# A change to a kernel

A Trainium2 kernel in raw Bass. Each change is traced through the code before it is run; then its result is given, and at the end why.

## The inputs

From the reference program:

~~~python
D_MODEL = 1024
BATCH = 1
SEQ = 256
DEPTH = 1
DEC_BATCH = 1
DEC_SEQ = 1024
PAST_LEN = 512
GRID_W = 64
D_CONV = 512
CONV_WIDTH = 31
N_HEADS_NA = 8
HEAD_DIM = 64
D_ATTN = N_HEADS_NA * HEAD_DIM
NA_ROWS_MAX = 8
NA_COLS = 16
N_EXPERTS = 16
D_EXPERT = 2048
EC_CAPACITY = 2
N_MOD = 6
EPS = 1e-6
D_IN = 2 * D_CONV + 3 * D_ATTN + 2 * D_MODEL
kernel_name = "hybrid_conformer_natten_ec_diffusion_step"
_drawn_inputs = setup_inputs
def setup_inputs(seed: int = 0) -> dict:
    key = jax.random.key(seed)
    ks = jax.random.split(key, 24)
    def nrm(k, shape, scale):
        return jax.random.normal(k, shape, jnp.float32) * scale
    L = DEPTH
    return {
        'x_prompt': nrm(ks[0], (BATCH, SEQ, D_MODEL), 1.0),
        'x_sample': nrm(ks[1], (DEC_BATCH, DEC_SEQ, D_MODEL), 1.0),
        'cache_ctx_k': nrm(ks[2], (DEC_BATCH, L, PAST_LEN, N_HEADS_NA, HEAD_DIM), 1.0),
        'cache_ctx_v': nrm(ks[3], (DEC_BATCH, L, PAST_LEN, N_HEADS_NA, HEAD_DIM), 1.0),
        'c': nrm(ks[4], (DEC_BATCH, D_MODEL), 1.0),
        'c_ctx': nrm(ks[5], (D_MODEL,), 1.0),
        'w_ada': nrm(ks[6], (L, D_MODEL, N_MOD * D_MODEL), 0.5 * D_MODEL ** -0.5),
        'b_ada': nrm(ks[7], (L, N_MOD * D_MODEL), 0.02),
        'norm1_g': 1.0 + nrm(ks[8], (L, D_MODEL), 0.02),
        'w_in': nrm(ks[9], (L, D_MODEL, D_IN), D_MODEL ** -0.5),
        'conv_dw_w': nrm(ks[10], (L, CONV_WIDTH, D_CONV), CONV_WIDTH ** -0.5),
        'conv_dw_b': nrm(ks[11], (L, D_CONV), 0.02),
        'conv_ln_g': 1.0 + nrm(ks[12], (L, D_CONV), 0.02),
        'conv_ln_b': nrm(ks[13], (L, D_CONV), 0.02),
        'w_conv_pw': nrm(ks[14], (L, D_CONV, D_MODEL), D_CONV ** -0.5),
        'na_rpb': nrm(ks[15], (L, N_HEADS_NA, 2 * NA_ROWS_MAX - 1, 2 * NA_COLS - 1), 0.1),
        'w_attn_o': nrm(ks[16], (L, D_ATTN, D_MODEL), D_ATTN ** -0.5),
        'w_out': nrm(ks[17], (L, D_MODEL, D_MODEL), D_MODEL ** -0.5),
        'norm2_g': 1.0 + nrm(ks[18], (L, D_MODEL), 0.02),
        'w_router': nrm(ks[19], (L, D_MODEL, N_EXPERTS), D_MODEL ** -0.5),
        'w_gate_e': nrm(ks[20], (L, N_EXPERTS, D_MODEL, D_EXPERT), D_MODEL ** -0.5),
        'w_up_e': nrm(ks[21], (L, N_EXPERTS, D_MODEL, D_EXPERT), D_MODEL ** -0.5),
        'w_down_e': nrm(ks[22], (L, N_EXPERTS, D_EXPERT, D_MODEL), D_EXPERT ** -0.5),
        'final_g': 1.0 + nrm(ks[23], (D_MODEL,), 0.02),
    }
def setup_inputs(seed=0):
    import zlib
    import numpy as np
    out = dict(_drawn_inputs(seed))
    spreads = {}
    factors = {'cache_ctx_k': 6.553,
     'cache_ctx_v': 5.582,
     'norm1_g': 3.104,
     'conv_dw_b': 8.0,
     'conv_ln_g': 8.0,
     'conv_ln_b': 8.0,
     'na_rpb': 174.183,
     'norm2_g': 7.209,
     'final_g': 23.729}
    for name, (base, spread) in spreads.items():
        noise = np.random.default_rng([zlib.crc32(name.encode()), seed]).standard_normal(out[name].shape)
        drawn = base * np.exp(spread * noise) if base else spread * noise
        out[name] = __import__('jax').numpy.asarray(drawn.astype(out[name].dtype))
    for name, factor in factors.items():
        out[name] = (out[name] * factor).astype(out[name].dtype)
    return out
~~~

## The kernel

This version passes the check below. Parts that the changes do not touch are left out, as marked.

~~~python
from contextlib import ExitStack
import numpy as np
import concourse.bass as bass
from concourse import mybir
ALU = mybir.AluOpType
ACT = mybir.ActivationFunctionType
F32 = mybir.dt.float32
F32R = mybir.dt.float32r
U32 = mybir.dt.uint32
AX_X = mybir.AxisListType.X
ds = bass.ds
P = 128
D = 1024
KD = D // P
TS, TP = 1024, 256
T = TS + TP
NT = T // P
GRID_W = 64
ROWS = TS // GRID_W
PAST = 512
DC = 512
KC = DC // P
TAPS = 31
PAD = TAPS // 2
DH = 64
HEADS = 8
# ... lines 27 to 32 left out
MASKED = -1e30
RPB_R, RPB_C = 15, 31
SLOTS = 14
# ... lines 36 to 40 left out
PAIRS = []
# ... lines 42 to 45 left out
def window_masks():
# ... lines 47 to 49 left out
    col = np.where((kc >= start) & (kc < start + 16), 0.0, MASKED).astype(np.float32)
# ... lines 51 to 54 left out
def backbone(nc, A, O):
    ctx = ExitStack()
    with ctx:
        def sem(name):
            return ctx.enter_context(nc.semaphore(name))
        arena_at = -(-nc.sbuf_base // 32) * 32
        arena = ctx.enter_context(nc.sbuf_tensor("arena", [P, 53120], F32))
        def at(off, *dims):
            n = int(np.prod(dims))
            v = arena[:, off:off + n]
            if len(dims) == 1:
                return v
            names = "abcd"[:len(dims)]
            return v.rearrange(f"p ({' '.join(names)}) -> p {' '.join(names)}",
                               **{k: d for k, d in zip(names, dims)})
        def rounded_at(name, off, *dims):
            v = nc.alloc_sbuf_tensor_at(name, [P, int(np.prod(dims))], F32R, offset=arena_at + 4 * off)
            return v[:, :].rearrange("p (a b) -> p a b", a=dims[0])
# ... lines 73 to 79 stand in the diff
        hT = at(HT, KD, T)
        conv = at(CONV, KC, CONV_W)
        glu = at(GLU, KC, GLU_W)
        qT = at(Q, KC, T)
        kT = at(K, KC, T)
        vtok = at(V, NT, DC)
        xin = at(K, NT, D)
        ws = [at(R + 2048 * i, KD, 256) for i in range(4)]
        sg = at(R + 8192, 2, 512)
        sq = [at(R + 7168, KC, 512), at(R + 2048, KC, 512)]
        rs = at(GLU + 2944, T)
        bias = [[(at(GLU + 2944 * i + 1472 * h, SLOTS, GRID_W), at(GLU + 2944 * i + 1472 * h + 896, 9, GRID_W))
# ... lines 92 to 101 stand in the diff
        wm = [at(R + 3072 * i, 24, P) for i in range(2)]
        w_up = [rounded_at(f"w_up{i}", R + 6144 + 2048 * i, 16, P) for i in range(2)]
        w_down = [rounded_at(f"w_down{i}", R + 3072 * i, 16, P) for i in range(2)]
# ... lines 105 to 144 left out
        C = R + 10240
        def const(*dims):
            nonlocal C
            v = at(C, *dims)
            C += int(np.prod(dims))
            return v
        ident, ones = const(P), const(P)
# ... lines 152 to 156 left out
        dw = const(KC, TAPS)
        wr = const(KD, NE)
        ss, std, rstd = const(NT), const(NT), const(NT)
        eps = const(1)
# ... lines 161 to 175 stand in the diff
        modrow = at(C + P + DC, 2, 256)
        braw = at(C, 2, SLOTS, GRID_W)
        mask = at(C + 2 * SLOTS * GRID_W, 10, GRID_W)
        gs = [at(GLU + 4096, 2, 512), at(C, 2, 512)]
# ... lines 180 to 193 left out
        rpbp = nc.dram_tensor("rpbp", (RP + NR + RP,), F32, kind="Internal")
        rpbp_ap = rpbp.ap()
        w_in = A["w_in"][0].rearrange("(k p) n -> p k n", p=P)
        w_ada = A["w_ada"][0].rearrange("(k p) n -> p k n", p=P)
# ... lines 198 to 207 left out
        ws_in = [sem(f"ws_in{i}") for i in range(4)]
        wm_in = [sem(f"wm_in{i}") for i in range(2)]
        slot_in = [sem(f"slot_in{i}") for i in range(6)]
        bias_in, b14_ok = sem("bias_in"), sem("b14_ok")
# ... lines 212 to 220 left out
        pads, u_ready, sg_ok, u_free, qk_free = (sem(n) for n in ("pads", "u_ready", "sg_ok", "u_free", "qk_free"))
        v_ready, v_done = sem("v_ready"), sem("v_done")
        chain = sem("chain")
        conv_done = sem("conv_done")
# ... lines 225 to 232 stand in the diff
        wh_ok, wl_ok, hh_ok, hl_ok = sem("wh_ok"), sem("wl_ok"), sem("hh_ok"), sem("hl_ok")
# ... lines 234 to 239 left out
        xhat_out, state_out, y_out = sem("xhat_out"), sem("state_out"), sem("y_out")
# ... lines 241 to 245 left out
        ht_ready, hhi_ok, hlo_ok = sem("ht_ready"), sem("hhi_ok"), sem("hlo_ok")
# ... lines 247 to 303 stand in the diff
        @block.sync
        def _(sp):
            def vec(name, row):
                n = int(np.prod(A[name].shape)) // P
                flat = A[name]
                while len(flat.shape) > 1:
                    flat = flat[0]
                sp.dma_start(rows[row:row + n, :], flat.rearrange("(k p) -> k p", p=P)).then_inc(rows_in, 16)
            for name, key in (("c", "c"), ("c_ctx", "ctx"), ("norm1_g", "n1"), ("norm2_g", "n2"), ("b_ada", "bada"),
                              ("conv_dw_b", "dwb"), ("conv_ln_g", "lng"), ("conv_ln_b", "lnb")):
                vec(name, CV[key])
            sp.dma_start(dwr[0:TAPS, :], A["conv_dw_w"][0]).then_inc(dwr_in, 16)
# ... lines 316 to 329 stand in the diff
            sp.dma_start(rpbp_ap[RP + NR:].rearrange("(a b) -> a b", a=1), eps_zero[0:1, 0:RP]).then_inc(rpb_done, 16)
            sp.dma_start(rpbp_ap[RP:RP + NR].rearrange("(a b) -> a b", a=HEADS),
                         A["na_rpb"][0].rearrange("h r c -> h (r c)")).then_inc(rpb_done, 16)
            for j in range(8):
# ... lines 334 to 336 left out
                n0 = 2 * DC * (j // 4) + P * (j % 4)
                ws_load(j % 2, w_in, n0, n0 + DC)
# ... lines 339 to 345 stand in the diff
            sp.wait_ge(dw_ok, 1)
            sp.wait_ge(colv_ok, 1)
            sp.dma_start(mask, A["window_masks"]).then_inc(mask_in, 16)
            def load_bias(hp):
                for h in range(2):
                    for half in range(2):
                        off = RP + (1 - half) * RPB_C + 15 - (GRID_W - 1)
                        src = bass.AP(rpbp, off + (2 * hp + h) * RPB_R * RPB_C,
                                      [[1, GRID_W], [RPB_C, SLOTS], [1, GRID_W]])
                        sp.dma_start(braw[64 * half:64 * half + 64, h, :, :], src).then_inc(bias_in, 16)
# ... lines 356 to 360 left out
            sp.dma_start(O["state_k"][0, 0].rearrange("(t p) h d -> p t (h d)", p=P), kst).then_inc(state_out, 16)
            sp.wait_ge(v_done, 20)
            sp.dma_start(O["state_v"][0, 0].rearrange("(t p) h d -> p t (h d)", p=P), vtok[:, 8:10, :]).then_inc(state_out, 16)
            sp.wait_ge(ln_var, 2)
            sp.dma_start(vc, A["cache_ctx_v"][0, 0].rearrange("(t p) h d -> p t (h d)", p=P)).then_inc(vc_in, 16)
# ... lines 366 to 380 stand in the diff
                with sp.Fori(0, 3) as i:
# ... lines 382 to 445 left out
        def _(pool):
            nc.gpsimd.memset(ident, 0.0).then_inc(idents, 1)
# ... lines 448 to 451 left out
            nc.gpsimd.affine_select(out=ident, in_=ident, compare_op=ALU.not_equal, fill=1.0, base=0,
                                    pattern=[[-1, P]], channel_multiplier=1).then_inc(idents, 1)
# ... lines 454 to 492 stand in the diff
                    nc.gpsimd.indirect_dma_start(
                        out=xg[0:cap, i, :], out_offset=None, in_=xhat,
                        in_offset=bass.IndirectOffsetOnAxis(ap=gidx[0:cap, i:i + 1].bitcast(U32), axis=0)).then_inc(gathered, 16)
            def scatter(e):
                pool.wait_ge(ye_ok, e * 3 + 3)
                pool.wait_ge(sidx_ok, e + 1)
                pool.sem_inc(pool_turn, 1)
                nc.gpsimd.indirect_dma_start(
                    out=yacc, out_offset=bass.IndirectOffsetOnAxis(ap=sidx[:, 0:1].bitcast(U32), axis=0),
                    in_=ye, in_offset=None, compute_op=ALU.add).then_inc(scattered, 16)
                nc.gpsimd.indirect_dma_start(
                    out=yacc.rearrange("t (n c) -> (t n) c", n=4),
                    out_offset=bass.IndirectOffsetOnAxis(ap=sidx[:, 1:2].bitcast(U32), axis=0),
                    in_=yep, in_offset=None, compute_op=ALU.add).then_inc(scattered, 16)
# ... lines 507 to 514 left out
        def _(pe):
            def mm(out, lhsT, rhs, start, stop):
                return nc.tensor.matmul(out, lhsT, rhs, start=start, stop=stop)
            def tr(out, in_, n):
                return nc.tensor.transpose(out, in_, ident[0:n, 0:n])
# ... lines 520 to 600 left out
            for tc, (t0, n) in enumerate(TOK):
# ... lines 602 to 605 left out
                if tc < 2:
                    for h in (2 * tc, 2 * tc + 1):
                        if h < 2:
                            pe.wait_ge(ks_done, h + 1)
                        else:
                            pe.wait_ge(kc_done, h - 1)
                        for t in range(PAST // P):
                            last = tr(bank[6 + h % 2][:, P * t:P * t + P], kraw[:, t, P * h:P * h + P], P)
                        last.then_inc(kc_ready, 1)
            pe.wait_ge(kc_done, 4)
# ... lines 616 to 681 stand in the diff
                        pe.wait_ge(wm_in[s], i * 64 + (256 * tc + 64))
                        pe.wait_ge(m_free, i * 2 + (8 * tc + s + 1))
                        for which, k0, src, c0 in ((2, 16, conv, CONV_AT[tc]), (3, 20, qT, t0)):
# ... lines 685 to 855 left out
        def _(act):
# ... lines 857 to 936 left out
            for t in range(2):
                act.wait_ge(ks_ready, t + 1)
                A_(kst[:, t, :], bank[6 + t][:, :], ACT.Copy).then_inc(ks_done, 1)
# ... lines 940 to 948 left out
            for tc, (t0, n) in enumerate(TOK):
                c0 = CONV_AT[tc]
                for k in range(KC):
                    act.wait_ge(ln_norm, 4 * tc + k + 1)
                    last = A_(conv[:, k, c0:c0 + n], conv[:, k, c0:c0 + n], ACT.Silu, scale=colv[:, CV["lng"] + k:CV["lng"] + k + 1],
# ... lines 954 to 1002 stand in the diff
            def sigmoids(s, n, before):
                act.wait_ge(m_ready, before + 1)
# ... lines 1005 to 1012 stand in the diff
                    A_(h_up[q][:, :, 0:n], hT[:, 2 * q:2 * q + 2, t0:t0 + n], ACT.Copy).then_inc(hh_ok, 1)
# ... lines 1014 to 1082 left out
            def xe_leave(e, c0, c1):
                for c in range(c0, c1):
                    act.wait_ge(tin_ready, e * 16 + 8)
                    A_(xeT[:, c, :], bank[c // 4][:, P * (c % 4):P * (c % 4) + P], ACT.Identity,
                       bias=sh2[:, c, 0:1], scale=A2[:, c, 0:1]).then_inc(xe_act, 1)
# ... lines 1088 to 1149 left out
        def _(dve):
            V_ = nc.vector
            steps = [0]
# ... lines 1153 to 1218 left out
            base = steps[0]
# ... lines 1220 to 1231 left out
            for tc, (t0, n) in enumerate(TOK):
                c0 = CONV_AT[tc]
                dve.wait_ge(ln_sum, tc + 1)
                for k in range(KC):
                    V_.scalar_tensor_tensor(out=conv[:, k, c0:c0 + n], in0=bank[2 * tc][:, 0:n], scalar=-1.0 / DC,
                                            in1=conv[:, k, c0:c0 + n], op0=ALU.mult, op1=ALU.add).then_inc(ln_mid, 1)
            for tc, (t0, n) in enumerate(TOK):
# ... lines 1239 to 1242 left out
                link(V_.reciprocal(rs[:, t0:t0 + n], rs[:, t0:t0 + n]))
                for k in range(KC):
                    V_.tensor_tensor(conv[:, k, c0:c0 + n], conv[:, k, c0:c0 + n], rs[:, t0:t0 + n], ALU.mult).then_inc(ln_norm, 1)
            dve.wait_ge(ada_copied, 26)
# ... lines 1247 to 1313 stand in the diff
            def gated(s, t0, n, c, before):
# ... lines 1315 to 1317 left out
                last.then_inc(m_free, 1)
                dve.wait_ge(m_free, before + 3)
                V_.tensor_tensor(merged[:, ds(c, 1), t0:t0 + n].rearrange("p a n -> p (a n)"),
                                 gs[s][:, 0, 0:n], gs[s][:, 1, 0:n], ALU.add).then_inc(m_done, 1)
# ... lines 1322 to 1418 left out
            src = [affT[0:GP, 0:TS // 2], work[0:GP, :]]
# ... lines 1420 to 1548 left out
~~~

## The check

Each version is built for the chip and then run in the instruction-level simulator with its race detector on. The run must end, and the outputs must be finite and agree with the reference within bounds. A version can fail by a data race, a semaphore race, a deadlock, NaN or inf, wrong values, a read of memory that it has not written, or a refusal by the build. The simulator fills memory that was never written with NaN and refuses most reads of bytes that still belong to an earlier tile.

## Change 1, to the kernel above

~~~diff
--- before.py
+++ after.py
@@ -73,7 +73,8 @@
         def plain_at(name, off, *dims):
             v = nc.alloc_sbuf_tensor_at(name, [P, int(np.prod(dims))], F32, offset=arena_at + 4 * off)
             return v[:, :].rearrange("p (a b) -> p a b", a=dims[0])
-        bank = [ctx.enter_context(nc.psum_tensor(f"bank{i}", [P, 512], F32)) for i in range(8)]
+        psum = ctx.enter_context(nc.psum_tensor("bank", [P, 8 * 512], F32))
+        bank = [psum[:, 512 * i:512 * i + 512] for i in range(8)]
         HT, CONV, GLU = 0, 10240, 15480
         Q, K, V = 21400, 26520, 31640
         R = 36760
@@ -92,10 +93,8 @@
                  for h in range(2)] for i in range(2)]
         kcT = at(R, KC, PAST)
         vc = at(R + 2048, PAST // P, DC)
-        S = at(R + 4096, 2, 576)
-        Pr = at(R + 5248, 2, 1088)
-        PT = at(R + 7424, 2, 1152)
-        qz = at(R + 9728, 4, P)
+        PT = at(R + 4096, 2, 9 * P)
+        Ploc = [[at(R + 6400 + 1152 * i + 576 * h, 576) for h in range(2)] for i in range(2)]
         kraw = at(R + 4096, PAST // P, DC)
         kst = at(R + 6144, 2, DC)
         merged = at(K, KD, T)
@@ -161,15 +160,16 @@
         small = const(3, 16)
         marks = const(16)
         eps_zero = const(64)
-        otok = const(2, P)
-        mx, nmx, sums = const(2, 3), const(2), const(4, 2)
-        rsum, rinv = const(4), const(4)
+        mx, nmx, sums = const(2, 2, 2), const(2, 2), const(2, 2, 2)
+        rsum, recip = const(2, 2), const(2, 2)
+        rinv, over = const(2, P), const(2, P)
         lg, aff = const(NT, NE), const(NT, NE)
         gT, iT = const(2, NE), const(2, NE + 1)
         gidx, sidx = const(2), const(2)
         GP = 2 * 32 + NE
         vals, valsR, idxu = const(P), const(P), const(P)
         idxf, idxfR = const(P), const(P)
+        Pctx = [[at(R + 8704, PAST), at(R + 9216, PAST)], [at(R + 9728, PAST), at(C - 5 * P, PAST)]]
         half_off, quarter = const(1), const(1)
         iP = const(NE)
         rows, dwr = at(C, P), at(C + P, DC)
@@ -225,8 +225,8 @@
         kc_ready, kc_done, ks_ready, ks_done = sem("kc_ready"), sem("kc_done"), sem("ks_ready"), sem("ks_done")
         ln_sum, ln_mid, ln_sq, ln_var, ln_std, ln_norm, ln_done = (
             sem(n) for n in ("ln_sum", "ln_mid", "ln_sq", "ln_var", "ln_std", "ln_norm", "ln_done"))
-        bias_ok, qz_ok = sem("bias_ok"), sem("qz_ok")
-        s_ready, s_added, nmax_ok, p_ok = sem("s_ready"), sem("s_added"), sem("nmax_ok"), sem("p_ok")
+        bias_ok = sem("bias_ok")
+        s_loc, s_ctx, s_added, c_max, nmax_ok, p_ok = (sem(n) for n in ("s_loc", "s_ctx", "s_added", "c_max", "nmax_ok", "p_ok"))
         tg_ready, tg_act, tg_dve, o_done = sem("tg_ready"), sem("tg_act"), sem("tg_dve"), sem("o_done")
         m_ready, m_sig, m_done = sem("m_ready"), sem("m_sig"), sem("m_done")
         up6, down6 = sem("up6"), sem("down6")
@@ -247,57 +247,44 @@
         pr_ready, pv_ok, pt_ready, psil_ok, hp_ok = (sem(n) for n in ("pr_ready", "pv_ok", "pt_ready", "psil_ok", "hp_ok"))
         ye_ok, sidx_ok, scattered = sem("ye_ok"), sem("sidx_ok"), sem("scattered")
         sq8, std8, y_ok = sem("sq8"), sem("std8"), sem("y_ok")
-        pe_turn, pool_turn = sem("pe_turn"), sem("pool_turn")
-        m_free, vv_ready, s_part, sum_ok, rinv_ok = (sem(n) for n in ("m_free", "vv_ready", "s_part", "sum_ok", "rinv_ok"))
+        pool_turn = sem("pool_turn")
+        m_free, vv_ready, sum_ok, recip_ok, rinv_ok = (sem(n) for n in ("m_free", "vv_ready", "sum_ok", "recip_ok", "rinv_ok"))
         rinv6, router = sem("rinv6"), sem("router")
-        UNITS = []
-        for i, (r0, nr, sl) in enumerate(PAIRS):
-            UNITS += [(i, r0 * GRID_W, nr, sl, hd) for hd in range(2)]
-        for i in range(TP // P):
-            UNITS += [(len(PAIRS) + i, TS, 0, 0, hd) for hd in range(2)]
-        NU = len(UNITS)
-        LOCAL_UNITS = 2 * len(PAIRS)
-        def blocks(u):
-            qt, tok, nr, _, _ = UNITS[u]
+        HP = HEADS // 2
+        TILES = [(i, r0 * GRID_W, nr, sl) for i, (r0, nr, sl) in enumerate(PAIRS)]
+        TILES += [(len(PAIRS) + i, TS, 0, 0) for i in range(TP // P)]
+        NTL = len(TILES)
+        NP = HP * NTL
+        LOC = [TILES[g % NTL][2] > 0 for g in range(NP)]
+        NLOC = sum(LOC)
+        LOC0 = [sum(LOC[:g]) for g in range(NP + 1)]
+        def groups(g):
+            nr = TILES[g % NTL][2]
             if nr == 0:
-                return [[(b * P, P, ("v", tok // P + b)) for b in range(TP // P)]]
-            g = [[(b * P, P, ("v", tok // P + b)) for b in range(4)],
-                 [(576 + b * P, P, ("c", b)) for b in range(4)]]
-            if nr == 9:
-                g.append([(512, GRID_W, ("v", tok // P + 4))])
-            return g
-        GROUPS = []
-        def order():
-            out = [("S", 0)]
-            for u in range(NU):
-                if u + 1 < NU:
-                    out.append(("S", u + 1))
-                if u >= 1:
-                    out.append(("V", u - 1))
-                out.append(("T", u))
-                if u >= 3 and u % 2:
-                    out.append(("O", (u - 3) // 2))
-            out += [("V", NU - 1), ("O", NU // 2 - 1)]
-            return out
-        ORDER = order()
-        for kind, n in ORDER:
-            if kind == "T":
-                GROUPS += [("P", n, g) for g in range(len(blocks(n)))]
-            if kind == "O":
-                GROUPS.append(("O", n, 0))
-        NG = len(GROUPS)
-        assert NG % 3 == 0, NG
-        BY_DVE = [k == "P" and g == 0 for k, _, g in GROUPS]
-        NG_DVE, NG_ACT = sum(BY_DVE), NG - sum(BY_DVE)
-        def group_done_at(eng, hh, par, i):
-            n = sum(x == BY_DVE[i] for x in BY_DVE[:i + 1])
-            if BY_DVE[i]:
-                eng.wait_ge(tg_dve, hh * (2 * NG_DVE) + (par * NG_DVE + n))
-            else:
-                eng.wait_ge(tg_act, hh * (2 * NG_ACT) + (par * NG_ACT + n))
-        def groups_before(eng, hh, par):
-            eng.wait_ge(tg_dve, hh * (2 * NG_DVE) + par * NG_DVE)
-            eng.wait_ge(tg_act, hh * (2 * NG_ACT) + par * NG_ACT)
+                return [("P", True), ("R", False)]
+            return [("LA", True), ("CA", False), ("LB", True), ("CB", True), ("R", False)]
+        GROUPS = [(g, kind, by_dve) for g in range(NP) for kind, by_dve in groups(g)]
+        GROUP_AT = {(g, kind): i for i, (g, kind, _) in enumerate(GROUPS)}
+        RING = []
+        for g in range(NP):
+            RING += [(g, kind) for kind, _ in groups(g)] + [(g, "O")]
+        RING_AT = {use: i for i, use in enumerate(RING)}
+        NG_DVE = sum(by_dve for _, _, by_dve in GROUPS)
+        NG_ACT = len(GROUPS) - NG_DVE
+        def ring_bank(use):
+            return bank[5 + RING_AT[use] % 3]
+        def group_done(eng, g, kind):
+            i = GROUP_AT[g, kind]
+            by_dve = GROUPS[i][2]
+            eng.wait_ge(tg_dve if by_dve else tg_act, sum(d == by_dve for _, _, d in GROUPS[:i + 1]))
+        def ring_free(eng, use):
+            i = RING_AT[use] - 3
+            if i >= 0:
+                g, kind = RING[i]
+                if kind == "O":
+                    eng.wait_ge(o_done, g + 1)
+                else:
+                    group_done(eng, g, kind)
         block = ctx.enter_context(nc.Block())
         def tile_groups():
             return [(c, tc) for tc in range(3) for c in range(KD)]
@@ -316,14 +303,17 @@
             def ws_load(s, src, n0, n1):
                 sp.dma_start(ws[s][:, :, 0:P], src[:, :, ds(n0, P)]).then_inc(ws_in[s], 16)
                 sp.dma_start(ws[s][:, :, P:2 * P], src[:, :, ds(n1, P)]).then_inc(ws_in[s], 16)
+            def ada_load(s, n0):
+                for k0 in range(0, KD, 4):
+                    sp.dma_start(ws[s][:, k0:k0 + 4, :], w_ada[:, k0:k0 + 4, ds(n0, 2 * P)]).then_inc(ws_in[s], 16)
             for s in range(4):
-                ws_load(s, w_ada, 256 * s, 256 * s + P)
+                ada_load(s, 256 * s)
                 if s < 3:
                     x_rows = A["x_sample"][0, 512 * s:512 * s + 512] if s < 2 else A["x_prompt"][0]
                     sp.dma_start(xin[:, 4 * s:min(4 * s + 4, NT), :], x_rows.rearrange("(t p) d -> p t d", p=P)).then_inc(x_in[s], 16)
             for s in range(4):
                 sp.wait_ge(ada_ready, s + 1)
-                ws_load(s, w_ada, 1024 + 256 * s, 1024 + 256 * s + P)
+                ada_load(s, 1024 + 256 * s)
             sp.dma_start(wr, A["w_router"][0].rearrange("(k p) n -> p k n", p=P)).then_inc(wr_in, 16)
             sp.wait_ge(rpb_zero, 1)
             sp.dma_start(rpbp_ap[0:RP].rearrange("(a b) -> a b", a=1), eps_zero[0:1, 0:RP]).then_inc(rpb_done, 16)
@@ -339,7 +329,7 @@
                 for a in range(2):
                     n = 8 + 2 * j + a
                     sp.wait_ge(ada_ready, n - 1)
-                    ws_load(2 + a, w_ada, 256 * n, 256 * n + P)
+                    ada_load(2 + a, 256 * n)
             for jj in range(2):
                 sp.wait_ge(u_ready, 6 * (7 + jj))
                 ws_load(jj, w_in, 2048 + 256 * jj, 2048 + 256 * jj + P)
@@ -366,15 +356,15 @@
             for hp in range(1, 4):
                 sp.wait_ge(b14_ok, 2 * hp)
                 load_bias(hp)
-            sp.wait_ge(o_done, 4 * NU // 2)
-            sp.wait_ge(tg_act, 4 * NG_ACT)
-            sp.wait_ge(tg_dve, 4 * NG_DVE)
+            sp.wait_ge(o_done, NP)
+            sp.wait_ge(tg_act, NG_ACT)
+            sp.wait_ge(tg_dve, NG_DVE)
             sp.wait_ge(state_out, 32)
             def wm_load(s, n0):
                 for k0, nk, src in ((0, 8, w_in[:, :, ds(n0 + 2560, P)]), (8, 8, w_in[:, :, ds(n0 + 3584, P)]),
                                     (16, 4, w_pw[:, :, ds(n0, P)]), (20, 4, w_ao[:, :, ds(n0, P)])):
                     sp.dma_start(wm[s][:, k0:k0 + nk, :], src).then_inc(wm_in[s], 16)
-            sp.wait_ge(vv_ready, 4 * NU)
+            sp.wait_ge(vv_ready, NP)
             wm_load(0, 0)
             wm_load(1, P)
             for tc in range(3):
@@ -454,39 +444,52 @@
             nc.gpsimd.memset(eps_zero[0:1, :], 0.0).then_inc(rpb_zero, 1)
             nc.gpsimd.memset(glu, 0.0).then_inc(pads, 1)
             pool.wait_ge(conv_done, 1)
-            nc.gpsimd.memset(qz, 0.0).then_inc(qz_ok, 1)
-            pool.wait_ge(qz_ok, 1)
-            pool.wait_ge(qk_free, 15)
             pool.wait_ge(mask_in, 16)
-            for hh in range(2):
-                for par in range(2):
-                    pool.wait_ge(bias_in, hh * 128 + (64 * par + 64))
-                    if hh == 0 and par == 1:
+            def bias_rows(hp, h):
+                m = mask[:, 0:1, :].to_broadcast((P, SLOTS, GRID_W))
+                nc.gpsimd.tensor_tensor(bias[hp % 2][h][0], braw[:, h, :, ::-1], m, ALU.add).then_inc(b14_ok, 1)
+            def bias_nine(hp, h):
+                b14, b9 = bias[hp % 2][h]
+                pool.wait_ge(b14_ok, 2 * hp + h + 1)
+                if h == 0:
+                    nc.gpsimd.tensor_tensor(b9, b14[:, 2:11, :], mask[:, 1:10, :], ALU.add).then_inc(bias_ok, 1)
+                else:
+                    nc.gpsimd.tensor_tensor(b9[:, 1:9, :], b14[:, 2:10, :], mask[:, 1:9, :], ALU.add).then_inc(bias_ok, 1)
+                    nc.gpsimd.tensor_tensor(b9[:, 0:1, :], b14[:, 10:11, :], mask[:, 9:10, :], ALU.add).then_inc(bias_ok, 1)
+            pool.wait_ge(bias_in, 64)
+            for h in range(2):
+                bias_rows(0, h)
+            for h in range(2):
+                bias_nine(0, h)
+            for g in range(NP):
+                hp, i = divmod(g, NTL)
+                pool.wait_ge(p_ok, 2 * g + 2)
+                if g >= 2:
+                    group_done(pool, g - 2, "R")
+                if LOC[g]:
+                    nc.gpsimd.tensor_tensor(rsum[:, g % 2, :], sums[:, g % 2, :, 0], sums[:, g % 2, :, 1], ALU.add).then_inc(sum_ok, 1)
+                else:
+                    nc.gpsimd.tensor_copy(rsum[:, g % 2, :], sums[:, g % 2, :, 1]).then_inc(sum_ok, 1)
+                pool.wait_ge(recip_ok, g + 1)
+                nc.gpsimd.tensor_copy(rinv[:, g % 2, :].rearrange("p (a n) -> p a n", a=2),
+                                      recip[:, g % 2, :].unsqueeze(2).to_broadcast((P, 2, DH))).then_inc(rinv_ok, 1)
+                if hp + 1 < HP and i == 1:
+                    pool.wait_ge(bias_in, 64 * hp + 128)
+                    if hp == 0:
                         pool.wait_ge(ln_norm, 12)
-                    pool.wait_ge(qz_ok, (2 * hh + par) * NU + 1)
-                    for h in range(2):
-                        m = mask[:, 0:1, :].to_broadcast((P, SLOTS, GRID_W))
-                        nc.gpsimd.tensor_tensor(bias[par][h][0], braw[:, h, :, ::-1], m, ALU.add).then_inc(b14_ok, 1)
-                    pool.wait_ge(b14_ok, hh * 4 + (2 * par + 2))
-                    for h in range(2):
-                        b14, b9 = bias[par][h]
-                        nc.gpsimd.tensor_tensor(b9, b14[:, 2:11, :], mask[:, 1:10, :], ALU.add).then_inc(bias_ok, 1)
-                    for u in range(NU):
-                        qt, _, _, _, hd = UNITS[u]
-                        if hh or par or u >= 4:
-                            pool.wait_ge(s_ready, (2 * hh + par) * NU + u - 3)
-                        if u == 0:
-                            pool.wait_ge(bias_ok, hh * 4 + (2 * par + 2))
-                        pool.wait_ge(qz_ok, (2 * hh + par) * NU + u + 1)
-                        half = slice(64 * hd, 64 * hd + 64)
-                        nc.gpsimd.tensor_copy(qz[half, u % 4, :],
-                                              qT[half, 2 * hh + par, qt * P:qt * P + P]).then_inc(qz_ok, 1)
+                    else:
+                        pool.wait_ge(s_added, 2 * LOC0[NTL * hp])
+                    bias_rows(hp + 1, 0)
+                if hp + 1 < HP and i == 2:
+                    bias_rows(hp + 1, 1)
+                if hp + 1 < HP and i in (3, 4):
+                    bias_nine(hp + 1, i - 3)
             pool.wait_ge(xhat_out, 16 * NT)
             for tc, (_, n) in enumerate(TOK):
                 pool.wait_ge(x1_out[tc], 16 * (n // P))
             def gather(e):
                 pool.wait_ge(gidx_ok, e + 1)
-                if not isinstance(e, int):
+                if e > 0:
                     pool.wait_ge(tin_ready, e * 16)
                 pool.sem_inc(pool_turn, 1)
                 for i, cap in enumerate((CAP_S, CAP_P)):
@@ -616,66 +619,90 @@
             pe.wait_ge(ln_mid, 12)
             pe.wait_ge(ln_std, 3)
             pe.wait_ge(vc_in, 16)
-            SL, SC, TB, OB = (0, 1), (2, 3), (4, 5, 6), 7
-            def head_pair(t, tile_of, hp):
-                return t[:, ds(hp, 1), tile_of].rearrange("p a n -> p (a n)")
-            with pe.Fori(0, 2) as hh:
-                for par in range(2):
-                    hp = hh * 2 + par
-                    su = hh * (2 * NU) + par * NU
-                    sl_ = hh * (2 * LOCAL_UNITS) + par * LOCAL_UNITS
-                    gcount = 0
-                    for kind, u in ORDER:
-                        qt, tok, nr, _, hd = UNITS[min(u, NU - 1)]
-                        if kind == "S":
-                            pe.wait_ge(qz_ok, su + (u + 2))
-                            if u >= 2:
-                                pe.wait_ge(p_ok, su + (u - 1))
-                            if nr:
-                                if u >= 1:
-                                    pe.wait_ge(s_added, sl_ + u)
-                                w = nr * GRID_W // 2
-                                for b in range(2):
-                                    mm(bank[SL[b]][:, 0:w], qz[:, u % 4, :], head_pair(kT, slice(tok + b * w, tok + b * w + w), hp), True, True)
-                                last = mm(bank[SC[u % 2]][:, 0:PAST], qz[:, u % 4, :], head_pair(kcT, slice(0, PAST), hp), True, True)
-                            else:
-                                last = mm(bank[SC[u % 2]][:, 0:TP], qz[:, u % 4, :], head_pair(kT, slice(TS, T), hp), True, True)
-                            last.then_inc(s_ready, 1)
-                        if kind == "T":
-                            pe.wait_ge(p_ok, su + (u + 1))
-                            for g in blocks(u):
-                                if gcount >= 3:
-                                    group_done_at(pe, hh, par, gcount - 3)
-                                elif gcount == 0 and par:
-                                    groups_before(pe, hh, par)
-                                if g[0][1] < P:
-                                    pe.sem_inc(pe_turn, 1)
-                                for b, (col, n, _) in enumerate(g):
-                                    last = tr(bank[TB[gcount % 3]][0:n, P * b:P * b + P], Pr[:, u % 2, col:col + n], P)
-                                last.then_inc(tg_ready, 1)
-                                gcount += 1
-                        if kind == "V":
-                            g0 = GROUPS.index(("P", u, 0))
-                            flat = [(i, b, blk) for i, g in enumerate(blocks(u)) for b, blk in enumerate(g)]
-                            if hd == 0:
-                                pe.wait_ge(o_done, hh * NU + (par * NU // 2 + u // 2))
-                            seen = -1
-                            for m, (i, b, (col, n, (src, st))) in enumerate(flat):
-                                if i != seen:
-                                    group_done_at(pe, hh, par, g0 + i)
-                                    seen = i
-                                vsrc = vc if src == "c" else vtok
-                                last = mm(bank[OB][:, DH * hd:DH * hd + DH], PT[0:n, u % 2, P * (4 * i + b):P * (4 * i + b) + P],
-                                          vsrc[0:n, st, ds(hp * P + DH * hd, DH)], m == 0, m == len(flat) - 1)
-                            last.then_inc(vv_ready, 1)
-                        if kind == "O":
-                            pe.wait_ge(o_done, hh * NU + (par * NU // 2 + u + 1))
-                            group_done_at(pe, hh, par, gcount - 3)
-                            tr(bank[TB[gcount % 3]][:, 0:P], otok[:, u % 2, :], P).then_inc(tg_ready, 1)
-                            gcount += 1
-                groups_before(pe, hh, 2)
-            pe.wait_ge(tg_act, 4 * NG_ACT)
-            pe.wait_ge(tg_dve, 4 * NG_DVE)
+            HALF = (slice(0, DH), slice(DH, P))
+            def scores_local(g):
+                hp = g // NTL
+                qt, tok, nr, _ = TILES[g % NTL]
+                if LOC0[g]:
+                    pe.wait_ge(s_added, 2 * LOC0[g])
+                q = [qT[HALF[h], hp, P * qt:P * qt + P] for h in range(2)]
+                k = [kT[HALF[h], hp, tok:tok + nr * GRID_W] for h in range(2)]
+                if nr == 9:
+                    mm(bank[1][:, 0:64], q[0], k[0][:, 512:576], True, True)
+                last = mm(bank[2][:, :], q[1], k[1][:, 0:512], True, True)
+                last = mm(bank[0][:, :], q[0], k[0][:, 0:512], True, True)
+                if nr == 9:
+                    last = mm(bank[1][:, 448:512], q[1], k[1][:, 512:576], True, True)
+                last.then_inc(s_loc, 1)
+            def scores_context(g):
+                hp = g // NTL
+                qt, tok, nr, _ = TILES[g % NTL]
+                if g:
+                    pe.wait_ge(p_ok, 2 * g)
+                for h in range(2):
+                    keys = kcT[HALF[h], hp, :] if nr else kT[HALF[h], hp, TS:T]
+                    last = mm(bank[3 + h][:, 0:PAST if nr else TP], qT[HALF[h], hp, P * qt:P * qt + P], keys, True, True)
+                last.then_inc(s_ctx, 1)
+            def turn_weights(g):
+                nr = TILES[g % NTL][2]
+                for kind, _ in groups(g):
+                    h = 1 if kind[1:] == "B" or kind == "P" else 0
+                    pe.wait_ge(p_ok, 2 * g + (2 if kind in ("R", "P") else h + 1))
+                    ring_free(pe, (g, kind))
+                    out = ring_bank((g, kind))
+                    if kind == "P":
+                        for h in range(2):
+                            for b in range(2):
+                                last = tr(out[:, 256 * h + P * b:256 * h + P * b + P], Pctx[g % 2][h][:, P * b:P * b + P], P)
+                    elif kind == "R":
+                        if nr == 9:
+                            tr(out[0:64, 0:P], Ploc[g % 2][0][:, 512:576], P)
+                            tr(out[0:64, P:2 * P], Ploc[g % 2][1][:, 0:64], P)
+                        pe.wait_ge(rinv_ok, g + 1)
+                        last = mm(out[:, 2 * P:3 * P],
+                                  rinv[:, g % 2, :], ident, True, True)
+                    else:
+                        src = Pctx[g % 2][h]
+                        if kind[0] == "L":
+                            src = Ploc[g % 2][h][:, 64:576] if nr == 9 and h else Ploc[g % 2][h][:, 0:512]
+                        for b in range(4):
+                            last = tr(out[:, P * b:P * b + P], src[:, P * b:P * b + P], P)
+                    last.then_inc(tg_ready, 1)
+            def weigh(g):
+                hp = g // NTL
+                qt, tok, nr, _ = TILES[g % NTL]
+                ring_free(pe, (g, "O"))
+                out = ring_bank((g, "O"))
+                if nr:
+                    parts = [(b, vtok, tok // P + b) for b in range(4)] + [(4 + b, vc, b) for b in range(4)]
+                    if nr == 9:
+                        parts.append((8, vtok, tok // P + 4))
+                else:
+                    parts = [(b, vtok, tok // P + b) for b in range(2)]
+                    group_done(pe, g, "P")
+                for m, (b, src, t) in enumerate(parts):
+                    for h in range(2):
+                        if nr and b in (0, 4):
+                            group_done(pe, g, "LC"[b // 4] + "AB"[h])
+                        if b == 8 and h == 0:
+                            group_done(pe, g, "R")
+                        last = mm(out[HALF[h], 0:P], src[:, t, P * hp + DH * h:P * hp + DH * h + DH], PT[:, h, P * b:P * b + P],
+                           m == 0, m == len(parts) - 1)
+                last.then_inc(vv_ready, 1)
+            scores_local(0)
+            scores_context(0)
+            for g in range(NP + 1):
+                if g:
+                    turn_weights(g - 1)
+                if g + 1 < NP and LOC[g + 1]:
+                    scores_local(g + 1)
+                if g:
+                    weigh(g - 1)
+                if g + 1 < NP:
+                    scores_context(g + 1)
+            pe.wait_ge(o_done, NP)
+            pe.wait_ge(tg_act, NG_ACT)
+            pe.wait_ge(tg_dve, NG_DVE)
             for tc, (t0, n) in enumerate(TOK):
                 with pe.Fori(0, 4) as i:
                     for s in range(2):
@@ -954,49 +981,37 @@
                               bias=colv[:, CV["lnb"] + k:CV["lnb"] + k + 1])
                 last.then_inc(ln_done, 1)
             act.wait_ge(state_out, 32)
-            SC, TB = (2, 3), (4, 5, 6)
-            plan = []
-            for kind, n in ORDER:
-                if kind == "S" and n >= 0:
-                    plan.append(("E", n))
-                if kind == "T":
-                    plan += [("G", GROUPS.index(("P", n, g))) for g in range(len(blocks(n)))]
-                if kind == "O":
-                    plan.append(("G", GROUPS.index(("O", n, 0))))
-            with act.Fori(0, 2) as hh:
-                for par in range(2):
-                    hp = hh * 2 + par
-                    su = hh * (2 * NU) + par * NU
-                    for kind, n in plan:
-                        if kind == "E":
-                            u = n
-                            nr = UNITS[u][2]
-                            act.wait_ge(nmax_ok, su + (u + 1))
-                            gprev = GROUPS.index(("P", u - 2, len(blocks(u - 2)) - 1)) + 1 if u >= 2 else 0
-                            if u >= 4:
-                                act.wait_ge(sum_ok, su + (u - 3))
-                            if u >= 2:
-                                act.wait_ge(tg_ready, hh * (2 * NG) + (par * NG + gprev))
-                            if nr:
-                                act.wait_ge(s_added, hh * (2 * LOCAL_UNITS) + (par * LOCAL_UNITS + u + 1))
-                                A_(Pr[:, u % 2, 0:nr * GRID_W], S[:, u % 2, 0:nr * GRID_W], ACT.Exp, bias=nmx[:, u % 2:u % 2 + 1],
-                                   accum_out=sums[:, u % 4, 0:1])
-                                A_(Pr[:, u % 2, 576:576 + PAST], bank[SC[u % 2]][:, 0:PAST], ACT.Exp, bias=nmx[:, u % 2:u % 2 + 1],
-                                   accum_out=sums[:, u % 4, 1:2]).then_inc(p_ok, 1)
-                            else:
-                                A_(Pr[:, u % 2, 0:TP], bank[SC[u % 2]][:, 0:TP], ACT.Exp, bias=nmx[:, u % 2:u % 2 + 1],
-                                   accum_out=sums[:, u % 4, 1:2]).then_inc(p_ok, 1)
-                        elif not BY_DVE[n]:
-                            what, m, g = GROUPS[n]
-                            act.wait_ge(tg_ready, hh * (2 * NG) + (par * NG + n + 1))
-                            src = bank[TB[n % 3]]
-                            if what == "O":
-                                A_(qT[:, ds(hp, 1), P * m:P * m + P].rearrange("p a n -> p (a n)"), src[:, 0:P], ACT.Copy).then_inc(tg_act, 1)
-                            else:
-                                if m >= 2:
-                                    act.wait_ge(vv_ready, su + (m - 1))
-                                blk = blocks(m)[g]
-                                A_(PT[0:blk[0][1], m % 2, 512 * g:512 * g + P * len(blk)], src[0:blk[0][1], 0:P * len(blk)], ACT.Copy).then_inc(tg_act, 1)
+            def exponentials(g):
+                act.wait_ge(nmax_ok, g + 1)
+                if g >= 2:
+                    act.wait_ge(sum_ok, g - 1)
+                nr = TILES[g % NTL][2]
+                for h in range(2):
+                    m = nmx[:, g % 2, h:h + 1]
+                    if nr:
+                        A_(Ploc[g % 2][h][:, 0:64 * nr], Ploc[g % 2][h][:, 0:64 * nr], ACT.Exp, bias=m, accum_out=sums[:, g % 2, h, 0:1])
+                    n = PAST if nr else TP
+                    A_(Pctx[g % 2][h][:, 0:n], bank[3 + h][:, 0:n], ACT.Exp, bias=m, accum_out=sums[:, g % 2, h, 1:2]).then_inc(p_ok, 1)
+            def leave_ring(g, kind):
+                act.wait_ge(tg_ready, GROUP_AT[g, kind] + 1)
+                src = ring_bank((g, kind))
+                if kind == "R":
+                    if TILES[g % NTL][2] == 9:
+                        A_(PT[0:64, :, 8 * P:9 * P], src[0:64, 0:2 * P].rearrange("p (a n) -> p a n", a=2), ACT.Copy)
+                    if g >= 2:
+                        act.wait_ge(o_done, g - 1)
+                    A_(over[:, g % 2, :], src[:, 2 * P:3 * P], ACT.Copy).then_inc(tg_act, 1)
+                else:
+                    h, o = int(kind[1] == "B"), 512 if kind[0] == "C" else 0
+                    A_(PT[:, h, o:o + 512], src, ACT.Copy).then_inc(tg_act, 1)
+            for g in range(NP + 1):
+                mine = [kind for kind, by_dve in groups(g - 1) if not by_dve] if g else []
+                for kind in mine[0:1]:
+                    leave_ring(g - 1, kind)
+                if g < NP:
+                    exponentials(g)
+                for kind in mine[1:]:
+                    leave_ring(g - 1, kind)
             def weight_hi(s, loads):
                 act.wait_ge(wm_in[s], loads)
                 A_(w_up[s], wm[s][:, 0:16, :], ACT.Copy).then_inc(wh_ok, 1)
@@ -1005,8 +1020,9 @@
                 act.wait_ge(m_done, before + 1)
                 for g in range(2):
                     A_(gs[s][:, g, 0:n], bank[4 * s + g][:, 0:n], ACT.Sigmoid).then_inc(m_sig, 1)
-            act.wait_ge(s_added, 4 * LOCAL_UNITS)
-            act.wait_ge(tg_act, 4 * NG_ACT)
+            act.wait_ge(s_added, 2 * NLOC)
+            act.wait_ge(tg_act, NG_ACT)
+            act.wait_ge(vv_ready, NP)
             def h_hi(tc):
                 t0, n = TOK[tc]
                 for q in range(KD // 2):
@@ -1247,67 +1263,58 @@
             link(V_.tensor_tensor(mod[:, 16:48, :], modraw[:, 16:48, :], bcast(CV["bada"] + 16, 32), ALU.add))
             link(V_.scalar_tensor_tensor(out=A2, in0=sc2, scalar=1.0, in1=bcast(CV["n2"], KD), op0=ALU.add, op1=ALU.mult))
             V_.memset(marks[:, 5:6], 0.0).then_inc(mod2_ok, 1)
-            SL, SC, TB, OB = (0, 1), (2, 3), (4, 5, 6), 7
-            plan = []
-            for kind, n in ORDER:
-                if kind == "S":
-                    plan.append(("M", n))
-                if kind == "T":
-                    plan.append(("G", GROUPS.index(("P", n, 0))))
-                if kind == "V":
-                    plan.append(("D", n))
-            base = steps[0]
-            with dve.Fori(0, 2) as hh:
-                for par in range(2):
-                    hp = hh * 2 + par
-                    su = hh * (2 * NU) + par * NU
-                    link_n = [base]
-                    dve.wait_ge(bias_ok, hh * 4 + (2 * par + 2))
-                    for kind, n in plan:
-                        if kind == "M":
-                            u = n
-                            _, _, nr, sl, hd = UNITS[u]
-                            dve.wait_ge(s_ready, su + (u + 1))
-                            if u >= 2:
-                                dve.wait_ge(p_ok, su + (u - 1))
-                            sc_bank = bank[SC[u % 2]]
-                            if nr:
-                                w = nr * GRID_W // 2
-                                V_.tensor_reduce(mx[:, u % 2, 2:3], sc_bank[:, 0:PAST], AX_X, ALU.max).then_inc(s_part, 1)
-                                for b in range(2):
-                                    bt = bias[par][hd][0][:, sl - 1:sl - 1 + nr, :] if nr == 8 else bias[par][hd][1]
-                                    bt = bt.rearrange("p a n -> p (a n)")[:, b * w:b * w + w]
-                                    V_.tensor_tensor_reduce(S[:, u % 2, b * w:b * w + w], bank[SL[b]][:, 0:w], bt, 1.0, MASKED,
-                                                            ALU.add, ALU.max, mx[:, u % 2, b:b + 1]).then_inc(s_added if b else s_part, 1)
-                                dve.wait_ge(s_added, hh * (2 * LOCAL_UNITS) + (par * LOCAL_UNITS + u + 1))
-                                V_.tensor_reduce(nmx[:, u % 2:u % 2 + 1], mx[:, u % 2, 0:3], AX_X, ALU.max, negate=True).then_inc(nmax_ok, 1)
-                            else:
-                                V_.tensor_reduce(nmx[:, u % 2:u % 2 + 1], sc_bank[:, 0:TP], AX_X, ALU.max, negate=True).then_inc(nmax_ok, 1)
-                        if kind == "G":
-                            what, m, g = GROUPS[n]
-                            dve.wait_ge(tg_ready, hh * (2 * NG) + (par * NG + n + 1))
-                            if m >= 2:
-                                dve.wait_ge(vv_ready, su + (m - 1))
-                            blk = blocks(m)[0]
-                            V_.tensor_copy(PT[:, m % 2, 0:P * len(blk)], bank[TB[n % 3]][:, 0:P * len(blk)]).then_inc(tg_dve, 1)
-                            dve.wait_ge(p_ok, su + (m + 1))
-                            if UNITS[m][2]:
-                                V_.tensor_tensor(rsum[:, m % 4:m % 4 + 1], sums[:, m % 4, 0:1], sums[:, m % 4, 1:2], ALU.add).then_inc(sum_ok, 1)
-                            else:
-                                V_.tensor_copy(rsum[:, m % 4:m % 4 + 1], sums[:, m % 4, 1:2]).then_inc(sum_ok, 1)
-                            dve.wait_ge(sum_ok, su + (m + 1))
-                            V_.reciprocal(rinv[:, m % 4:m % 4 + 1], rsum[:, m % 4:m % 4 + 1]).then_inc(rinv_ok, 1)
-                        if kind == "D" and n % 2:
-                            m = n // 2
-                            dve.wait_ge(vv_ready, su + (n + 1))
-                            dve.wait_ge(rinv_ok, su + (n + 1))
-                            if m >= 2:
-                                dve.wait_ge(tg_ready, hh * (2 * NG) + (par * NG + GROUPS.index(("O", m - 2, 0)) + 1))
-                            for hd in range(2):
-                                u = n - 1 + hd
-                                last = V_.tensor_scalar(otok[:, m % 2, DH * hd:DH * hd + DH], bank[OB][:, DH * hd:DH * hd + DH],
-                                                        rinv[:, u % 4:u % 4 + 1], None, ALU.mult)
-                            last.then_inc(o_done, 1)
+            dve.wait_ge(state_out, 32)
+            dve.wait_ge(kc_done, 4)
+            V_.memset(PT[64:P, :, 8 * P:9 * P], 0.0)
+            def add_bias(g):
+                hp = g // NTL
+                qt, tok, nr, sl = TILES[g % NTL]
+                if g % NTL == 0:
+                    dve.wait_ge(bias_ok, 3 * hp + 3)
+                dve.wait_ge(s_loc, LOC0[g] + 1)
+                for h in range(2):
+                    b14, b9 = bias[hp % 2][h]
+                    bt = (b14[:, sl - 1:sl - 1 + nr, :] if nr == 8 else b9).rearrange("p a n -> p (a n)")
+                    src = psum[:, 0:64 * nr] if h == 0 else psum[:, 3 * 512 - 64 * nr:3 * 512]
+                    V_.tensor_tensor_reduce(Ploc[g % 2][h][:, 0:64 * nr], src, bt, 1.0, MASKED, ALU.add, ALU.max,
+                                            mx[:, g % 2, h, 0:1]).then_inc(s_added, 1)
+            def context_max(g, h):
+                n = PAST if TILES[g % NTL][2] else TP
+                V_.tensor_reduce(mx[:, g % 2, h, 1:2], bank[3 + h][:, 0:n], AX_X, ALU.max).then_inc(c_max, 1)
+            def leave_ring(g, kind):
+                dve.wait_ge(tg_ready, GROUP_AT[g, kind] + 1)
+                src = ring_bank((g, kind))
+                if kind == "P":
+                    V_.tensor_copy(PT[:, :, 0:256], src.rearrange("p (a n) -> p a n", a=2)).then_inc(tg_dve, 1)
+                else:
+                    h, o = int(kind[1] == "B"), 512 if kind[0] == "C" else 0
+                    V_.tensor_copy(PT[:, h, o:o + 512], src).then_inc(tg_dve, 1)
+            add_bias(0)
+            for g in range(NP + 1):
+                mine = [kind for kind, by_dve in groups(g - 1) if by_dve] if g else []
+                if g:
+                    dve.wait_ge(sum_ok, g)
+                    V_.reciprocal(recip[:, (g - 1) % 2, :], rsum[:, (g - 1) % 2, :]).then_inc(recip_ok, 1)
+                if g < NP:
+                    dve.wait_ge(s_ctx, g + 1)
+                    context_max(g, 0)
+                for kind in mine[0:1]:
+                    leave_ring(g - 1, kind)
+                if g < NP:
+                    context_max(g, 1)
+                    dve.wait_ge(c_max, 2 * g + 2)
+                    mine_at = slice(0, 2) if LOC[g] else slice(1, 2)
+                    V_.tensor_reduce(nmx[:, g % 2, :], mx[:, g % 2, :, mine_at], AX_X, ALU.max, negate=True).then_inc(nmax_ok, 1)
+                for kind in mine[1:]:
+                    leave_ring(g - 1, kind)
+                if g + 1 < NP and LOC[g + 1]:
+                    add_bias(g + 1)
+                if g:
+                    qt = TILES[(g - 1) % NTL][0]
+                    dve.wait_ge(vv_ready, g)
+                    out = ring_bank((g - 1, "O"))
+                    group_done(dve, g - 1, "R")
+                    V_.tensor_tensor(qT[:, (g - 1) // NTL, P * qt:P * qt + P], out[:, 0:P], over[:, (g - 1) % 2, :], ALU.mult).then_inc(o_done, 1)
             def weight_lo(s, tiles):
                 dve.wait_ge(wh_ok, tiles)
                 V_.tensor_tensor(w_down[s], wm[s][:, 0:16, :], w_up[s].bitcast(F32), ALU.subtract).then_inc(wl_ok, 1)
~~~

### Trace

1. Hunks in order.
- PSUM: one `psum` tensor [128, 4096], `bank[i]` as slices.
- `S, Pr, qz` go. `PT` at R+4096 (2×1152); `Ploc[i][h]` at R+6400+1152i+576h.
- New consts `mx, nmx, sums, rsum, recip, rinv, over`; `Pctx` at R+8704, R+9216, R+9728 and C−640.
- Semaphores `s_loc, s_ctx, c_max, recip_ok` added; `qz_ok, s_ready, pe_turn, s_part` dropped.
- `TILES`, `groups`, `RING` on banks 5 to 7.
- `ada_load`: two DMAs per slot, 32 increments as before.
- SP end-of-attention waits recounted.
- Pool: bias building, `rsum`, `rinv`.
- PE, ACT, DVE attention loops rewritten and unrolled.

2. Sizes. NU/2 covered 8 sample and 2 prompt tiles, so NTL = 10, NP = 40, NLOC = 32. SBUF: `Ploc` ends at R+8704, `Pctx[1][0]` at R+10240, where the consts start. `Pctx[1][1]` aliases `vals..idxfR` (640 words, 512 used). The const area grows by about 256 words; the total cannot be formed, since lines 152 to 156 are left out.

3. PE loop order. Prologue: `scores_local(0)`, `scores_context(0)`. Trip g=0: `scores_local(1)` (waits `s_added` ≥ 2), then `scores_context(1)`, which waits `p_ok` ≥ 2. Trip g=1: `turn_weights(0)`, `scores_local(2)`, `weigh(0)`, `scores_context(2)`. Does trip 0 complete? DVE: `add_bias(0)`, `context_max(0,·)`, `nmax_ok` = 1. ACT: `exponentials(0)` gives `p_ok` = 2. It completes.

4. Deadlock in trip 1? Ring for tile 0: LA bank 5, CA 6, LB 7, CB 5, R 6, O 7; tile 1 starts at index 6, bank 5.
- CB waits LA done (DVE). DVE g=1 waits `sum_ok` ≥ 1 (Pool after `p_ok` 2, met), `s_ctx` ≥ 2 (met in PE trip 0), then leaves LA.
- R waits CA (ACT, first thing in its g=1) and `rinv_ok` ≥ 1 (Pool after `recip_ok` 1).
- `scores_local(2)` waits `s_added` ≥ 4: `add_bias(1)` ran at the end of DVE g=0.
- `weigh(0)` needs LB, CB from DVE g=1, issued before `add_bias(2)`, and R from ACT after `exponentials(1)`, which needs `nmax_ok` 2 from DVE g=1.
- DVE `add_bias(2)` needs `s_loc` 3, given before `weigh(0)`.
No cycle. At g=10, `add_bias(10)` sits in DVE trip 9 and waits `bias_ok` ≥ 6, which Pool gives at i = 3, 4. At trip 40 the loops drain with `vv_ready` = `o_done` = 40.

5. `Ploc[g%2]` reuse. `add_bias(2)` writes `Ploc[0]`; `turn_weights(0)` read it. `add_bias` waits `s_loc` ≥ 3, raised by matmuls issued after those transposes. The Trainium skill (TensorE: Matmul & The Clock Gate) states that matmuls start and end in program order, so the increment covers them. `Pctx[0]` is written by `exponentials(2)` after `nmax_ok` 3, which follows `s_ctx` 3, issued after `turn_weights(0)`. Closed.

6. `PT` has one copy per head, no parity. `leave_ring(1, ·)` waits `tg_ready` from `turn_weights(1)`, issued after `weigh(0)` in PE order. Ordered.

7. The memset. `V_.memset(PT[64:P, :, 8 * P:9 * P], 0.0)` carries no increment. PE reads `PT[:, h, 8P:9P]` after `group_done(pe, g, "LA")`, a later DVE increment. Those bytes were `kraw` (guarded by `kc_done` 4, which follows the transposes) and `kst` from R+6144 (guarded by `state_out` ≥ 32). A later DVE increment stands in for the memset's completion; this is a possible report, not a certain one.

8. ACT "R" copy. `A_(PT[0:64, :, 8P:9P], ...)` has no increment of its own, and the next `A_` into `over` raises `tg_act`. Same pattern as step 7.

9. Same-engine dependences on DVE. `nmx` reduces `mx[:, g%2, :, 0:2]`. It waits `c_max` ≥ 2g+2. The element `mx[.., h, 0]` comes from `add_bias(g)`, which raises `s_added`; DVE never waits on `s_added` itself, where the removed code had `dve.wait_ge(s_added, ...)`. Is it ordered transitively? For g=0, `c_max` = 2 comes from later DVE instructions, so it rests on in-order completion. The removed code had the same reliance for the `s_part` writes, never waited on, which shows only that a later increment of the same engine was used before. ACT's in-place Exp on `Ploc` likewise hangs on `nmax_ok`. Likely accepted.

10. Banks 3, 4. `scores_context(g)` waits `p_ok` ≥ 2g, ACT done with both. DVE `context_max(g,1)` precedes `nmax_ok`, which precedes ACT's read, so DVE and ACT never share the bank. Ring banks: O of tile g is reused three uses later under `o_done` ≥ g+1. R is read by ACT only.

11. Row tiles. Heads use `HALF` partitions 0:64 and 64:128 as the contraction, so they are different row tiles. For nr = 9: head 0 writes `bank[1][:, 0:64]`, then head 1 writes bank 2, head 0 bank 0, and head 1 writes `bank[1][:, 448:512]`. All four have no semaphore between them, and all outputs span 128 partitions. The Trainium skill (PSUM — Partial Sum Buffer) states that different row tiles may not access the same bank at once and that software must synchronise them; two such writes into one bank × quadrant raise a collision. The two matmuls in between separate the bank 1 writes in time, but no wait orders them. Is nr = 9 ever reached? `PAIRS` is left out, but `b9`, the 576 widths and the old `nr == 9` group show it is: interior pairs span 9 rows. The removed code avoided row tiles through the zero-padded `qz` with K = 128. Against this: the third matmul is on the same row tile as the first and ends after it, and matmuls start in order. Whether the fourth must wait for the third to begin streaming after the first is done depends on how the detector models this; the third can only start after the first leaves that tile, and the fourth starts after the third. The order looks chosen for that, and the chain holds physically.

12. Other row-tile pairs. `scores_context` uses banks 3 and 4, separate. `weigh` uses column tiles, partitions 0:64 and 64:128, in different quadrants, so each `start` clears only its own bits. The R group: two transposes and one matmul in one bank, all K = 128, each overwriting; the second start clears bits only.

13. Values. Head 1 with nr = 9 reads `psum[:, 960:1536]`: rows 8 first, then 0 to 7. `b9[:, 0:1]` = `b14[10]+mask[9]` and `b9[1:9]` = `b14[2:10]+mask[1:9]` match that rotation; transposes use `[64:576]` and `[0:64]`. `rinv.T @ ident` gives [head dims, queries], matching `out[HALF[h], 0:P]`. For b = 8, `vtok[:, tok//P+4]` is read on all 128 partitions against zeros; tile index ≤ 9 and written. The `tensor_tensor_reduce` input crosses banks 0 to 1, a read that DVE allows.

14. Pool. `rsum[g%2]` write after DVE's read at g−2: Pool waited `recip_ok` g−1 earlier. `rinv` write waits R of g−2. `recip[(g−1)%2]` write versus Pool's read two tiles earlier: `sum_ok` g is a later Pool increment, with no wait on `rinv_ok`; consecutive Pool instructions keep per-core order on the same partitions, a possible report. Removed `qk_free` ≥ 15 wait: PE lost its path through `qz_ok`; the PE waits that might cover `qT` lie in left-out lines, though `kc_done` 4 and `ln_mid` 12 come late. `bias[0]` at GLU+0 follows `conv_done`.

15. Weighing. No deadlock and no wrong value were found. The riskiest access is the pair of row-tile writes into bank 1 (step 11), held apart only by matmul order; after it come the increments that stand for earlier same-engine instructions (steps 7 to 9, 14). Any fault would show as a data race; none is certain, so a pass is the narrow forecast.

Verdict before the run: it passes the check (chance of passing: 52 in 100).

### Result

The version failed with a data race.

~~~text
PsumBankConflict: PSUM bank conflict (core 0): PE WRITE(bank) and the earlier PE WRITE(bank) both use PSUM bank 1, partitions 0-31, and nothing orders them: the earlier instruction is PE instruction #943 and engine PE is only synchronized with PE instructions through #933. PSUM collision: two Tensor Engine matmuls from different row tiles (stationary operands at SBUF partitions 0 and 64, tiling mode 64x128) write the same PSUM bank quadrant (partitions 0-127 and 0-127) without ordering. The PE array runs different row tiles of one tiling mode concurrently; on trn2 this is NRT error 1004 (PSUM_COLLISION) at 4 or more fp32 columns per matmul and silently wrong sums at 1-2 columns.
Prior Instruction I-2549 :  PE Matmult wait:S[s_added]>=4 out=[dt.float32@bank_set+512:[[4096, 128], [1, 64]]] in=[dt.float32@arena_set+27032:[[53120, 64], [1, 64]], dt.float32@arena_set+21656:[[53120, 64], [1, 128]]] start_tensor_calc=True stop_tensor_calc=True tile_size=(64, 128) tile_position=(0, 0) 
Current Instruction I-2552 :  PE Matmult out=[dt.float32@bank_set+960:[[4096, 128], [1, 64]]] in=[dt.float32@arena_set+3426712:[[53120, 64], [1, 64]], dt.float32@arena_set+3421336:[[53120, 64], [1, 128]]] start_tensor_calc=True stop_tensor_calc=True tile_size=(64, 128) tile_position=(64, 0)  update:S[s_loc]++1
~~~

## Trying a fix

Step 11 found it: I-2549, at partition 0, fills `bank[1][:, 0:64]`; I-2552, at partition 64, fills `bank[1][:, 448:512]`. PE is synchronized only through #933, before both. Matmul order is no wait, so the second write needs one on the first's completion.

~~~diff
--- before.py
+++ after.py
@@ -226,5 +226,5 @@
         ln_sum, ln_mid, ln_sq, ln_var, ln_std, ln_norm, ln_done = (
             sem(n) for n in ("ln_sum", "ln_mid", "ln_sq", "ln_var", "ln_std", "ln_norm", "ln_done"))
-        bias_ok = sem("bias_ok")
+        bias_ok, nine_ok = sem("bias_ok"), sem("nine_ok")
         s_loc, s_ctx, s_added, c_max, nmax_ok, p_ok = (sem(n) for n in ("s_loc", "s_ctx", "s_added", "c_max", "nmax_ok", "p_ok"))
         tg_ready, tg_act, tg_dve, o_done = sem("tg_ready"), sem("tg_act"), sem("tg_dve"), sem("o_done")
@@ -629,8 +629,9 @@
                 k = [kT[HALF[h], hp, tok:tok + nr * GRID_W] for h in range(2)]
                 if nr == 9:
-                    mm(bank[1][:, 0:64], q[0], k[0][:, 512:576], True, True)
+                    mm(bank[1][:, 0:64], q[0], k[0][:, 512:576], True, True).then_inc(nine_ok, 1)
                 last = mm(bank[2][:, :], q[1], k[1][:, 0:512], True, True)
                 last = mm(bank[0][:, :], q[0], k[0][:, 0:512], True, True)
                 if nr == 9:
+                    pe.wait_ge(nine_ok, sum(TILES[x % NTL][2] == 9 for x in range(g + 1)))
                     last = mm(bank[1][:, 448:512], q[1], k[1][:, 512:576], True, True)
                 last.then_inc(s_loc, 1)
~~~

Each nine-row tile raises `nine_ok` once and waits for the count of such tiles up to `g`, so the head 0 write has completed before head 1 enters bank 1. The increment precedes its wait on PE, so no deadlock arises. Banks 0, 2, 3 and 4 each see one row tile. The run stopped at the first nine-row tile, so the R transposes, the zeroed rows of `PT` and the later phases remain untested and may hide a fault. Chance of passing: 76 in 100.

The patched version passed the check.

The pass confirms that completion of the first bank 1 write had to be ordered before the last one, and `nine_ok` supplies that, so the patch cures the fault; the patched version was not run on a chip. It gives up any overlap between those two matmuls and keeps the rest of the change. The printed code shows no other bank whose quadrants both row tiles write without a wait.

## Why change 1 failed

The Trainium skill (PSUM — Partial Sum Buffer) states that different row tiles may not access one bank at the same time and that software must synchronise them; disjoint columns do not help. Before the change, the zero-padded `qz` made every score matmul contract over 128 partitions, so no two score matmuls ran in different row tiles. On a chip such an overlap raises a collision error; whether the two intervening matmuls prevent it in time was not run.

The trace in hindsight. Step 11 found the pair, cited the rule and noted "no wait orders them", then argued it away: "the third can only start after the first leaves that tile" and "the chain holds physically". That was assumed, and no printed line supports it as an ordering. In-order start and end of matmuls does not make the first end before the fourth starts. "The order looks chosen for that" read intent in place of a wait. That made step 15's "none is certain" wrong, and the forecast of a pass with it.

Step 12's "all K = 128" holds. Step 4 says that `weigh(0)` needs R, but in `weigh` PE waits for R only under `if b == 8 and h == 0`, which an eight-row tile such as tile 0 does not reach; there it is DVE that waits for R before it reads `over`. The finding of no cycle is unaffected. The code behind the doubts in steps 7 to 9 and 14 stands unchanged in the patched version, whose pass settles only that the simulator accepts it.

To carry over. When a change splits a contraction into partition halves, list every PSUM bank that matmuls from both halves write on the same quadrants, and either give each half its own bank or require, before the later matmul, an explicit drain of PE or a wait on an increment that covers the completion of the earlier one. The increment may be on the earlier matmul itself or on a matmul issued after it, and the wait may reach PE through another engine. Other matmuls queued in between do not count as that wait.
